# A change to a kernel

A Trainium2 kernel in Tile for eight cores. Each change is traced through the code before it is run; then its result is given, and at the end why.

## The inputs

From the reference program:

~~~python
D_MODEL = 1024
BATCH = 1
SEQ = 1024
DEPTH = 1
SSD_EXPAND = 2
D_INNER = SSD_EXPAND * D_MODEL
SSD_HEAD_DIM = 64
SSD_HEADS = D_INNER // SSD_HEAD_DIM
SSD_GROUPS = 4
SSD_HEADS_PER_GROUP = SSD_HEADS // SSD_GROUPS
SSD_STATE = 128
SSD_CONV = 4
SSD_CHUNK = 128
SSD_CONV_DIM = D_INNER + 2 * SSD_GROUPS * SSD_STATE
MLA_HEADS = 16
MLA_Q_LORA = 256
MLA_KV_LORA = 128
MLA_NOPE = 64
MLA_ROPE = 32
MLA_QK_DIM = MLA_NOPE + MLA_ROPE
MLA_V_DIM = 64
MLA_WIDTH = MLA_HEADS * MLA_V_DIM
ROPE_THETA = 10000.0
ATTN_Q_BLOCK = 128
D_FF = 2816
FFN_CONV = 3
NORM_EPS = 1e-6
OFF_Z = D_INNER
OFF_XBC = OFF_Z + SSD_CONV_DIM
OFF_DT = OFF_XBC + SSD_HEADS
OFF_QA = OFF_DT + MLA_Q_LORA
OFF_KVA = OFF_QA + MLA_KV_LORA
OFF_KR = OFF_KVA + MLA_ROPE
IN_COLS = OFF_KR + 2 * D_MODEL
kernel_name = "hybrid_ssd_mla_gated_convffn"
~~~

The reference program's inputs, by name, type and shape, before any split over the cores:

~~~text
x: bfloat16 [1, 1024, 1024]
norm_mix_g: bfloat16 [1, 1024]
w_in: bfloat16 [1, 1024, 7616]
conv_ssd_w: bfloat16 [1, 4, 3072]
conv_ssd_b: bfloat16 [1, 3072]
dt_bias: bfloat16 [1, 32]
a_log: bfloat16 [1, 32]
d_skip: bfloat16 [1, 32]
ssd_norm_g: bfloat16 [1, 2048]
w_ssd_proj: bfloat16 [1, 2048, 1024]
q_a_norm_g: bfloat16 [1, 256]
w_uq: bfloat16 [1, 256, 1536]
kv_a_norm_g: bfloat16 [1, 128]
w_ukv: bfloat16 [1, 128, 2048]
q_norm_g: bfloat16 [1, 96]
k_norm_g: bfloat16 [1, 96]
w_mla_proj: bfloat16 [1, 1024, 1024]
gate_b: bfloat16 [1, 2048]
w_o: bfloat16 [1, 1024, 1024]
norm_ffn_g: bfloat16 [1, 1024]
w_up: bfloat16 [1, 1024, 5632]
conv_ffn_w: bfloat16 [1, 3, 5632]
conv_ffn_b: bfloat16 [1, 5632]
w_down: bfloat16 [1, 2816, 1024]
~~~

## The kernel

This version passes the check below.

~~~python
import ml_dtypes
import numpy as np
import concourse.bass as bass
from concourse import mybir
A = mybir.AluOpType
AF = mybir.ActivationFunctionType
BF = mybir.dt.bfloat16
F16 = mybir.dt.float16
F32 = mybir.dt.float32
AX = mybir.AxisListType
G8 = [list(range(8))]
NEG = -1.0e30
EPS = 1e-6
SCALE = 96.0 ** -0.5
def input_shard_spec():
    return {"x": (None, ("core_a", "core_b", "hbm"), None)}
def _consts():
    i = np.arange(128)
    ident = np.eye(128, dtype=np.float32)
    triu = (i[:, None] <= i[None, :]).astype(np.float32)
    slow = (i[:, None] > i[None, :]).astype(np.float32)
    mneg = np.where(i[None, :] > i[:, None], NEG, 0.0).astype(np.float32)
    mnegT = np.ascontiguousarray(mneg.T)
    ones = np.ones((128, 128), np.float32)
    return np.concatenate([ident, triu, slow, mneg, mnegT, ones, 2.0 * ident], 1).astype(ml_dtypes.bfloat16)
def _rope():
    inv = (1.0 / (np.float32(10000.0) ** (np.arange(0, 32, 2, dtype=np.float32) / np.float32(32)))).astype(np.float32)
    ang = (np.arange(1024, dtype=np.float32)[:, None] * inv[None, :]).astype(np.float32)
    cs = np.stack([np.cos(ang), np.sin(ang)], 1).astype(np.float32)
    return np.ascontiguousarray(cs.reshape(8, 128, 32).transpose(1, 0, 2).reshape(128, 256))
def _halo():
    m = np.ones((8, 128, 2), np.float32)
    m[0] = 0.0
    return m.reshape(8 * 128, 2)
def kernel(tc, ins, outs):
    nc = tc.nc
    V, S, T, GP = nc.vector, nc.scalar, nc.tensor, nc.gpsimd
    ds = bass.ds
    W = ins["w_in"][0]
    Wk = W.rearrange("(k p) n -> p k n", p=128)
    c_dram = nc.inline_tensor(_consts(), name="c_bf")
    r_dram = nc.inline_tensor(_rope(), name="c_rope")
    h_dram = nc.inline_tensor(_halo(), name="c_halo")
    with tc.sbuf_pool(name="top", bufs=1) as top:
        ps_ctx = tc.psum_pool(name="ps", bufs=1)
        ps = ps_ctx.__enter__()
        def pa(shape, dt=F32, nm="pa"):
            return ps.tile(shape, dt, name=nm, tag="a", bufs=4)
        def pw(shape, dt=F32, nm="pw"):
            return ps.tile(shape, dt, name=nm, tag="w", bufs=2)
        ring_ctx = tc.tile_pool(name="ring", bufs=9)
        ring = ring_ctx.__enter__()
        def slot(shape=(128, 8, 512), dt=BF, nm="wr"):
            return ring.tile(list(shape), dt, name=nm, tag="wr")
        ms_ctx = tc.manual_schedule()
        ms_ctx.__enter__()
        xo = top.tile([128, 1024], BF, name="xo")
        xh = top.tile([2, 1024], BF, name="xh")
        nc.sync.dma_start(out=xo[:], in_=ins["x"][0])
        eps = top.tile([128, 1], F32, name="eps")
        V.memset(eps[:], EPS)
        dum0 = top.tile([128, 1], F32, name="dum0")
        S.activation(dum0[:], eps[:], AF.Square)
        cb = top.tile([128, 896], BF, name="cb")
        nc.sync.dma_start(out=cb[:], in_=c_dram[:, :])
        ident, triu, slow = cb[:, 0:128], cb[:, 128:256], cb[:, 256:384]
        mneg, mnegT, ones, ident2 = cb[:, 384:512], cb[:, 512:640], cb[:, 640:768], cb[:, 768:896]
        pid = nc.sync.partition_id()
        grp = pid // 2
        ve = top.tile([11, 128], BF, name="ve")
        row = lambda n, r: ins[n].rearrange("o (r c) -> (o r) c", c=128)
        nc.scalar.dma_start(out=ve[0:8, :], in_=row("norm_mix_g", 8))
        nc.scalar.dma_start(out=ve[8:10, :], in_=row("q_a_norm_g", 2))
        w448 = slot(nm="w448")
        nc.sync.dma_start(out=w448[:, :, 0:448], in_=Wk[:, :, 5120:5568])
        wx = slot(nm="wx")
        nc.sync.dma_start(out=wx[:, :, 0:256], in_=Wk[:, :, ds(2048 + pid * 256, 256)])
        bcv = top.tile([128, 64 + 192 + 4], BF, name="bcv")
        xs = top.tile([128, 16], BF, name="xs")
        nc.sync.dma_start(out=xs[:], in_=ins["x"][0][126:128, :].flatten().rearrange("(p f) -> p f", p=128))
        cwt = top.tile([5, 512], BF, name="cwt")
        cw, cbias = ins["conv_ssd_w"][0], ins["conv_ssd_b"]
        for (o, n, c0) in ((0, 256, pid * 256), (256, 128, 2048 + grp * 128), (384, 128, 2560 + grp * 128)):
            nc.sync.dma_start(out=cwt[0:4, o : o + n], in_=cw[:, ds(c0, n)])
            nc.sync.dma_start(out=cwt[4:5, o : o + n], in_=cbias[:, ds(c0, n)])
        hTo = top.tile([128, 8, 130], F16, name="hTo")
        vecE = top.tile([128, 11], F32, name="vecE")
        vecC = top.tile([128, 4, 6], F32, name="vecC")
        vecL = top.tile([128, 40], F32, name="vecL")
        gbh = top.tile([128, 16], F32, name="gbh")
        vecF = top.tile([128, 4, 44], F32, name="vecF")
        ts_ = top.tile([128, 8, 130], BF, name="ts_")
        tm_ = top.tile([128, 8, 130], BF, name="tm_")
        yT = top.tile([128, 8, 2, 130], BF, name="yT")
        oT = top.tile([128, 8, 130], BF, name="oT")
        id16 = top.tile([128, 128], F16, name="id16")
        GP.tensor_copy(id16[:], ident)
        p1_ctx = tc.tile_pool(name="p1", bufs=1)
        p1 = p1_ctx.__enter__()
        pA_ctx = tc.tile_pool(name="pA", bufs=1, side="right")
        pA = pA_ctx.__enter__()
        def rsq(out, ms, shape, nm, ms2=None):
            h = p1.tile(shape, F32, name=nm + "m", tag=nm + "m")
            yi = p1.tile(shape, mybir.dt.int32, name=nm + "i", tag=nm + "i")
            t = p1.tile(shape, F32, name=nm + "t", tag=nm + "t")
            y2 = p1.tile(shape, F32, name=nm + "y", tag=nm + "y")
            if ms2 is not None:
                V.tensor_tensor(h[:], ms, ms2, A.add)
                ms = h[:]
            V.tensor_scalar(h[:], ms, 0.5, 0.5 * EPS, A.mult, A.add)
            V.tensor_scalar(yi[:], h[:].bitcast(mybir.dt.int32), -0.5, float(0x5F3759DF - 0x400000), A.mult, A.add)
            y = yi[:].bitcast(F32)
            for o in (y2[:], out):
                if shape[-1] == 1:
                    V.scalar_tensor_tensor(t[:], y, h[:], y, A.mult, A.mult)
                else:
                    V.tensor_tensor(t[:], y, y, A.mult)
                    V.tensor_tensor(t[:], t[:], h[:], A.mult)
                V.scalar_tensor_tensor(o, t[:], 1.5, y, A.subtract, A.mult)
                y = o
        junk = p1.tile([128, 1024], BF, name="junk", tag="cv", bufs=2)
        st = pA.tile([128, 8], F32, name="st")
        xn = p1.tile([128, 1024], F16, name="xn", tag="cv", bufs=2)
        S.activation(junk[:, 0:576], xo[:, 0:576], AF.Square, accum_out=st[:, 0:1], scale=1.0 / 32)
        V.tensor_tensor_reduce(junk[:, 576:1024], xo[:, 576:1024], xo[:, 576:1024], 1.0 / 1024, 0.0, A.mult, A.add, st[:, 6:7])
        nc.scalar.dma_start(out=ve[10:11, :], in_=row("kv_a_norm_g", 1))
        nc.scalar.dma_start(out=bcv[:, 0:32], in_=ins["dt_bias"][0:1, :].partition_broadcast(128))
        nc.scalar.dma_start(out=bcv[:, 32:64], in_=ins["a_log"][0:1, :].partition_broadcast(128))
        rsq(st[:, 1:2], st[:, 0:1], [128, 1], "n0", ms2=st[:, 6:7])
        V.tensor_scalar(xn[:, 0:512], xo[:, 0:512], st[:, 1:2], None, A.mult)
        V.tensor_scalar(xn[:, 512:1024], xo[:, 512:1024], st[:, 1:2], None, A.mult)
        pv = pa([128, 11], BF, "pv")
        T.transpose(pv[:], ve[:], ident[0:11, 0:11])
        V.tensor_copy(vecE[:], pv[:])
        hT = p1.tile([128, 2, 8, 4, 128], F16, name="hT", tag="big16")
        latA = slot((128, 8, 384), F16, nm="latA")
        krA = p1.tile([128, 8, 32], F32, name="krA")
        dtaA = p1.tile([128, 8, 8], F32, name="dtaA")
        xhA = p1.tile([128, 8, 16], BF, name="xhA")
        cc_ctx = tc.collective(replica_groups=G8, shared_outs=[hT[:], latA[:], krA[:], dtaA[:], yT[:], oT[:], xhA[:]], sems=8)
        cc = cc_ctx.__enter__()
        for q in range(2):
            pt = pa([128, 4, 128], F16, "ptx")
            for i in range(4):
                k = q * 4 + i
                T.transpose(pt[:, i, :], xn[:, k * 128 : (k + 1) * 128], id16[:])
            V.tensor_tensor(
                hTo[:, 4 * q : 4 * q + 4, 2:130], pt[:], vecE[:, 4 * q : 4 * q + 4].unsqueeze(2).to_broadcast([128, 4, 128]), A.mult
            )
            cc.remote_dma_broadcast_einops(
                hT[:, q], hTo[:, 4 * q : 4 * q + 4, 2:130], remote_sem=cc.sems[q], repeat="R p k t -> S p R k t"
            )
        cc.wait_inc(cc.sems[0], 16, acquire=[hT[:, 0]])
        cc.wait_inc(cc.sems[1], 16, acquire=[hT[:, 1]])
        pm = pa([128, 448], F32, "pm")
        for k in range(8):
            T.matmul(pm[:], hTo[:, k, 2:130], w448[:, k, 0:448], start=k == 0, stop=k == 7)
        dta = pA.tile([128, 8, 2, 4], F32, name="dta")
        dtr = pA.tile([128, 32], F32, name="dtr")
        dta_a = pA.tile([128, 32], F32, name="dta_a")
        an = pA.tile([128, 32], F32, name="an")
        lat = pA.tile([128, 3, 128], F16, name="lat")
        krs = p1.tile([128, 32], F32, name="krs")
        lt = pA.tile([128, 384], F16, name="lt")
        S.activation(junk[:, 0:256], pm[:, 32:288], AF.Square, accum_out=st[:, 2:3], scale=1.0 / 16)
        S.activation(junk[:, 0:128], pm[:, 288:416], AF.Square, accum_out=st[:, 3:4], scale=128.0 ** -0.5)
        rsq(st[:, 4:6], st[:, 2:4], [128, 2], "n1")
        V.tensor_scalar(lt[:, 0:256], pm[:, 32:288], st[:, 4:5], None, A.mult)
        V.tensor_scalar(lt[:, 256:384], pm[:, 288:416], st[:, 5:6], None, A.mult)
        S.activation(krs[:], pm[:, 416:448], AF.Copy)
        V.tensor_tensor(dtr[:], pm[:, 0:32], bcv[:, 0:32], A.add)
        xc = p1.tile([128, 4, 1024], BF, name="xc")
        PX = {}
        def inproj_mm(m, kh):
            for hf in range(2):
                if kh == 0:
                    PX[m, hf] = pa([128, 512], F32, "px")
                px = PX[m, hf]
                for k in range(4 * kh, 4 * kh + 4):
                    T.matmul(px[:], wx[:, k, m * 128 : (m + 1) * 128], hT[:, k // 4, 4 * hf : 4 * hf + 4, k % 4, :], start=k == 0, stop=k == 7)
        def inproj_ev(m):
            pre = pA.tile([128, 1027], BF, name="pre", tag="pre", bufs=4)
            V.memset(pre[:, 0:3], 0.0)
            for hf in range(2):
                S.activation(pre[:, 3 + 512 * hf : 515 + 512 * hf], PX[m, hf][:], AF.Copy)
            return pre
        def tap3(m, pre):
            cv = p1.tile([128, 1024], F32, name="cv", tag="cv", bufs=2)
            S.activation(cv[:], pre[:, 3:1027], AF.Identity, bias=vecC[:, m, 4:5], scale=vecC[:, m, 3:4])
            return cv
        def tap(m, k, pre, cv):
            V.scalar_tensor_tensor(cv[:], pre[:, k : k + 1024], vecC[:, m, k : k + 1], cv[:], A.mult, A.add)
        def conv(m, pre, cv):
            for k in range(3):
                tap(m, k, pre, cv)
        def csilu(m, cv):
            S.activation(xc[:, m, :], cv[:], AF.Silu)
        pvc = pa([128, 4, 6], BF, "pvc")
        for m in range(4):
            T.transpose(pvc[:, m, 0:5], cwt[:, m * 128 : (m + 1) * 128], ident[0:5, 0:5])
        V.tensor_copy(vecC[:, :, 0:5], pvc[:, :, 0:5])
        dtap = pA.tile([128, 2, 4, 128], BF, name="dtap")
        def pconv(m, pre):
            px = pw([128, 1024], F32, "pcv")
            for hf in range(2):
                for k in range(4):
                    T.matmul(px[:, 512 * hf : 512 * hf + 512], dtap[:, m - 2, k, :], pre[:, 512 * hf + k : 512 * hf + k + 512], start=k == 0, stop=k == 3)
            return px
        def psilu(m, px):
            S.activation(xc[:, m, :], px[:], AF.Silu, bias=vecC[:, m, 4:5])
        inproj_mm(0, 0)
        pl = pa([128, 3, 128], F16, "pl")
        for i in range(3):
            T.transpose(pl[:, i, :], lt[:, i * 128 : (i + 1) * 128], id16[:])
        V.tensor_tensor(lat[:], pl[:], vecE[:, 8:11].unsqueeze(2).to_broadcast([128, 3, 128]), A.mult)
        cc.remote_dma_broadcast_einops(latA[:], lat[:].rearrange("p a b -> p (a b)"), remote_sem=cc.sems[2], repeat="R p f -> S p R f")
        cc.remote_dma_broadcast_einops(krA[:], krs[:], remote_sem=cc.sems[3], repeat="R p f -> S p R f")
        inproj_mm(1, 0)
        S.activation(an[:], bcv[:, 32:64], AF.Exp)
        S.activation(dta_a[:], dtr[:], AF.Abs)
        S.activation(dta_a[:], dta_a[:], AF.Exp, scale=-1.0)
        S.activation(dta_a[:], dta_a[:], AF.Ln, bias=1.0)
        V.scalar_tensor_tensor(
            dta[:, :, 0, :], dtr[:].rearrange("p (s h) -> p s h", s=8), 0.0, dta_a[:].rearrange("p (s h) -> p s h", s=8), A.max, A.add
        )
        V.scalar_tensor_tensor(
            dta[:, :, 1, :], dta[:, :, 0, :], -1.0, an[:].rearrange("p (s h) -> p s h", s=8), A.mult, A.mult
        )
        cc.remote_dma_broadcast_einops(
            dtaA[:], dta[:].rearrange("p s a b -> p s (a b)"), remote_sem=cc.sems[4], rearrange="R p S f -> S p R f"
        )
        cc.remote_dma_broadcast_einops(xhA[:], xs[:], remote_sem=cc.sems[7], repeat="R p f -> S p R f")
        cc.wait_inc(cc.sems[2], 16, acquire=[latA[:]])
        cc.wait_inc(cc.sems[3], 16, acquire=[krA[:]])
        cc.wait_inc(cc.sems[4], 16, acquire=[dtaA[:]])
        cc.wait_inc(cc.sems[7], 16, acquire=[xhA[:]])
        for e in range(2):
            GP.tensor_tensor(
                dtap[:, e], ident.unsqueeze(1).to_broadcast([128, 4, 128]), vecC[:, 2 + e, 0:4].unsqueeze(2).to_broadcast([128, 4, 128]), A.mult
            )
        inproj_mm(0, 1)
        p0 = inproj_ev(0)
        inproj_mm(1, 1)
        q1_ = inproj_ev(1)
        order = p1.tile([1, 8], F32, name="order")
        nc.sync.dma_start(out=order[:, 0:4].bitcast(F16), in_=hT[0:1, 0, 7, 0, 0:8])
        wuq = pA.tile([128, 2, 192], BF, name="wuq")
        wukv = pA.tile([128, 256], BF, name="wukv")
        nc.sync.dma_start(out=wuq[:], in_=ins["w_uq"][0].rearrange("(k p) n -> p k n", p=128)[:, :, ds(pid * 192, 192)])
        nc.sync.dma_start(out=wukv[:], in_=ins["w_ukv"][0][:, ds(pid * 256, 256)])
        nc.sync.dma_start(out=bcv[:, 64:160], in_=ins["q_norm_g"][0:1, :].partition_broadcast(128))
        nc.sync.dma_start(out=bcv[:, 160:256], in_=ins["k_norm_g"][0:1, :].partition_broadcast(128))
        rp = top.tile([128, 8, 2, 16], F32, name="rp")
        nc.sync.dma_start(out=rp[:].rearrange("p a b c -> p (a b c)"), in_=r_dram[:, :])
        order2 = p1.tile([1, 8], F32, name="order2")
        nc.sync.dma_start(out=order2[:], in_=dtaA[0:1, 7, :])
        nc.sync.dma_start(out=wx[:, :, 256:384], in_=Wk[:, :, ds(4096 + grp * 128, 128)])
        nc.sync.dma_start(out=wx[:, :, 384:512], in_=Wk[:, :, ds(4608 + grp * 128, 128)])
        for r in range(2):
            nc.sync.dma_start(out=xh[r : r + 1, :].rearrange("r (q f) -> r q f", f=16), in_=xhA[64 * r : 64 * r + 64, ds((pid + 7) % 8, 1), :])
        wz = slot((128, 8, 256), nm="wz")
        nc.sync.dma_start(out=wz[:], in_=Wk[:, :, ds(pid * 256, 256)])
        nc.sync.dma_start(out=bcv[:, 256:260], in_=ins["d_skip"][0:1, ds(pid * 4, 4)].partition_broadcast(128))
        vl1 = top.tile([40, 128], BF, name="vl1")
        nc.sync.dma_start(out=vl1[0:16, :], in_=row("ssd_norm_g", 16))
        nc.sync.dma_start(out=vl1[16:24, :], in_=row("norm_ffn_g", 8))
        nc.sync.dma_start(out=vl1[24:40, :], in_=row("gate_b", 16))
        hm = top.tile([128, 2], F32, name="hm")
        nc.sync.dma_start(out=hm[:], in_=h_dram[ds(pid * 128, 128), :])
        vl2 = top.tile([88, 128], BF, name="vl2")
        vl3 = top.tile([88, 128], BF, name="vl3")
        cfw = ins["conv_ffn_w"][0].rearrange("k (t c) -> (k t) c", c=128)
        nc.sync.dma_start(out=vl2[:], in_=cfw[0:88, :])
        nc.sync.dma_start(out=vl3[0:44, :], in_=cfw[88:132, :])
        nc.sync.dma_start(out=vl3[44:88, :], in_=row("conv_ffn_b", 44))
        def wchunk(src):
            t = slot()
            for s in range(2):
                nc.sync.dma_start(out=t[:, s * 4 : s * 4 + 4, :], in_=src[:, s * 4 : s * 4 + 4, :])
            return t
        qa = slot((128, 8, 2, 96), F32, nm="qa")
        ka = slot((128, 8, 2, 96), F32, nm="ka")
        wg = [wchunk(Wk[:, :, 5568 + 512 * i : 5568 + 512 * (i + 1)]) for i in range(4)]
        v1 = p1.tile([128, 8, 2, 66], BF, name="v1")
        qb = pA.tile([128, 8, 2, 96], F16, name="qb")
        kb_ = pA.tile([128, 8, 2, 98], F16, name="kb_")
        GP.memset(v1[:], 1.0)
        GP.memset(kb_[:, :, :, 96:98], 32.0)
        tabs = pA.tile([128, 2, 4, 8, 16], F32, name="tabs")
        gqk = pA.tile([128, 64], F32, name="gqk")
        for e in range(1, -1, -1):
            for i, (cs, g) in enumerate(((0, 0), (1, 1), (1, 0), (0, 1))):
                o = 64 + 96 * e + 64 + 16 * g
                GP.tensor_tensor(tabs[:, e, i], rp[:, :, cs, :], bcv[:, o : o + 16].unsqueeze(1).to_broadcast([128, 8, 16]), A.mult)
        GP.tensor_tensor(gqk[:], bcv[:, 64:128], bcv[:, 160:224], A.mult)
        def qkv(R):
            pq = pa([128, 448], F32, "pq")
            for k in range(2):
                T.matmul(pq[:, 0:192], latA[:, R, k * 128 : (k + 1) * 128], wuq[:, k, :], start=k == 0, stop=k == 1)
            T.matmul(pq[:, 192:448], latA[:, R, 256:384], wukv[:], start=True, stop=True)
            kv = pq[:, 192:448].rearrange("p (h d) -> p h d", h=2)
            S.activation(qa[:, R, :, :], pq[:, 0:192].rearrange("p (h d) -> p h d", h=2), AF.Copy)
            S.activation(v1[:, R, :, 0:64], kv[:, :, 64:128], AF.Copy)
            V.tensor_copy(ka[:, R, :, 0:64], kv[:, :, 0:64])
        for h in range(2):
            GP.tensor_copy(ka[:, :, h, 64:96], krA[:])
        kro = pA.tile([128, 8, 32], F32, name="kro")
        qro = pA.tile([128, 8, 2, 32], F32, name="qro")
        ta = pA.tile([128, 8, 2, 16], F32, name="ta")
        tb = pA.tile([128, 8, 2, 16], F32, name="tb")
        ssq = p1.tile([128, 2, 16], F32, name="ssq")
        rr = p1.tile([128, 2, 16], F32, name="rr")
        def krope():
            for (o, i1, i2, op) in ((0, 0, 1, A.subtract), (16, 2, 3, A.add)):
                GP.tensor_tensor(ta[:, :, 0], krA[:, :, 0:16], tabs[:, 1, i1], A.mult)
                GP.tensor_tensor(tb[:, :, 0], krA[:, :, 16:32], tabs[:, 1, i2], A.mult)
                GP.tensor_tensor(kro[:, :, o : o + 16], ta[:, :, 0], tb[:, :, 0], op)
        def qrope():
            bq = lambda i: tabs[:, 0, i].unsqueeze(2).to_broadcast([128, 8, 2, 16])
            for (o, i1, i2, op) in ((0, 0, 1, A.subtract), (16, 2, 3, A.add)):
                GP.tensor_tensor(ta[:], qa[:, :, :, 64:80], bq(i1), A.mult)
                GP.tensor_tensor(tb[:], qa[:, :, :, 80:96], bq(i2), A.mult)
                GP.tensor_tensor(qro[:, :, :, o : o + 16], ta[:], tb[:], op)
        def stats(e, src):
            for hf in range(2):
                sq = pA.tile([128, 8, 96], F32, name="sq", tag="sq", bufs=2)
                S.activation(sq[:], src[:, 4 * hf : 4 * hf + 4].rearrange("p r h d -> p (r h) d"), AF.Square, scale=96.0 ** -0.5)
                V.reduce_sum(ssq[:, e, 8 * hf : 8 * hf + 8], sq[:], axis=AX.X)
        krope()
        for R in range(8):
            qkv(R)
        qrope()
        stats(0, qa)
        stats(1, ka)
        v0 = tap3(0, p0)
        conv(0, p0, v0)
        kas = ka[:].rearrange("p r h d -> p (r h) d")
        GP.tensor_tensor(kas[:, :, 0:64], kas[:, :, 0:64], gqk[:].unsqueeze(1).to_broadcast([128, 16, 64]), A.mult)
        w1_ = tap3(1, q1_)
        ms_ctx.__exit__(None, None, None)
        ms_ctx = tc.manual_schedule(engines={mybir.EngineType.Pool, mybir.EngineType.SP, mybir.EngineType.PE})
        ms_ctx.__enter__()
        inproj_mm(2, 0)
        inproj_mm(2, 1)
        p2_ = inproj_ev(2)
        csilu(0, v0)
        inproj_mm(3, 0)
        inproj_mm(3, 1)
        rsq(rr[:], ssq[:], [128, 2, 16], "n3")
        V.tensor_scalar(rr[:, 1], rr[:, 1], SCALE, None, A.mult)
        r3 = lambda e: rr[:, e, :].unsqueeze(2)
        GP.tensor_tensor(
            qb[:].rearrange("p r h d -> p (r h) d")[:, :, 64:96], qro[:].rearrange("p r h d -> p (r h) d"), r3(0).to_broadcast([128, 16, 32]), A.mult
        )
        GP.tensor_tensor(
            kb_[:, :, :, 64:96],
            kro[:].unsqueeze(2).to_broadcast([128, 8, 2, 32]),
            rr[:, 1, :].rearrange("p (r h) -> p r h", h=2).unsqueeze(3).to_broadcast([128, 8, 2, 32]),
            A.mult,
        )
        V.tensor_tensor(
            qb[:].rearrange("p r h d -> p (r h) d")[:, :, 0:64], qa[:].rearrange("p r h d -> p (r h) d")[:, :, 0:64], r3(0).to_broadcast([128, 16, 64]), A.mult
        )
        V.tensor_tensor(kb_[:].rearrange("p r h d -> p (r h) d")[:, :, 0:64], kas[:, :, 0:64], r3(1).to_broadcast([128, 16, 64]), A.mult)
        px2 = pconv(2, p2_)
        p3_ = inproj_ev(3)
        px3 = pconv(3, p3_)
        psilu(2, px2)
        psilu(3, px3)
        qT = [p1.tile([97, 1024], F16, name="qT%d" % h) for h in range(2)]
        kT = [p1.tile([97, 1024], F16, name="kT%d" % h) for h in range(2)]
        def tpose(src, dst, h, nd, hf, eng):
            p = pa([97, 4, 128], F16, "ptq")
            for i in range(4):
                T.transpose(p[0:nd, i, :], src[:, 4 * hf + i, h, 0:nd], id16[:])
            o = dst[h][0:nd, 512 * hf : 512 * hf + 512]
            i_ = p[0:nd].rearrange("p a b -> p (a b)")
            if eng == 0:
                V.tensor_copy(o, i_)
            else:
                S.activation(o, i_, AF.Copy)
        zs = p1.tile([128, 8, 256], BF, name="zs")
        def zstep(R):
            pz = pa([128, 2, 256], F32, "pz")
            for r in range(2):
                for k in range(8):
                    T.matmul(pz[:, r, :], hT[:, k // 4, R + r, k % 4, :], wz[:, k, :], start=k == 0, stop=k == 7)
            zt = p1.tile([128, 2, 256], BF, name="zt", tag="zt", bufs=2)
            S.activation(zt[:], pz[:], AF.Tanh, scale=0.5)
            V.scalar_tensor_tensor(zs[:, R : R + 2, :], zt[:], 1.0, pz[:], A.add, A.mult)
        sth = p1.tile([2, 4], F32, name="sth")
        xhn = pA.tile([2, 1024], F16, name="xhn", tag="pre", bufs=4)
        S.activation(xhn[:], xh[:], AF.Square, accum_out=sth[:, 0:1], scale=1.0 / 32)
        rsq(sth[:, 1:2], sth[:, 0:1], [2, 1], "n2")
        V.tensor_scalar(xhn[:], xh[:], sth[:, 1:2], None, A.mult)
        conv(1, q1_, w1_)
        zstep(0)
        for h in range(2):
            tpose(qb, qT, h, 96, 0, 1)
            tpose(kb_, kT, h, 97, 0, 0)
        csilu(1, w1_)
        for h in range(2):
            tpose(qb, qT, h, 96, 1, 1)
            tpose(kb_, kT, h, 97, 1, 0)
        pth = pa([128, 8, 2], F16, "pth")
        for k in range(8):
            T.transpose(pth[:, k, :], xhn[:, k * 128 : (k + 1) * 128], id16[0:2, 0:2])
        V.tensor_tensor(hTo[:, :, 0:2], pth[:], vecE[:, 0:8].unsqueeze(2).to_broadcast([128, 8, 2]), A.mult)
        ms_ctx.__exit__(None, None, None)
        ms_ctx = tc.manual_schedule(engines={mybir.EngineType.SP, mybir.EngineType.Pool})
        ms_ctx.__enter__()
        pA_ctx.__exit__(None, None, None)
        ringB_ctx = tc.tile_pool(name="ringB", bufs=4, side="right", reuse_waits="tile")
        ringB = ringB_ctx.__enter__()
        wur = ins["w_up"][0].rearrange("(k p) n -> p k n", p=128)
        wdr = ins["w_down"][0].rearrange("(k p) n -> p k n", p=128)
        wq = []
        def upload(ch, pool):
            wu = pool.tile([128, 8, 512], BF, name="wr", tag="wr")
            nc.sync.dma_start(out=wu[:, :, 0:256], in_=wur[:, :, ch * 256 : ch * 256 + 256])
            nc.sync.dma_start(out=wu[:, :, 256:512], in_=wur[:, :, 2816 + ch * 256 : 2816 + ch * 256 + 256])
            wq.append(wu)
        mx = p1.tile([128, 2, 8], F32, name="mx")
        mq = p1.tile([128, 2, 8], F16, name="mq")
        def A1(h, j):
            nk = (j + 1) * 128
            s1 = pw([128, 1024], F32, "s1")
            for c0 in range(0, nk, 512):
                c1 = min(nk, c0 + 512)
                last = c1 == nk
                T.matmul(s1[:, c0:c1], qT[h][0:96, j * 128 : (j + 1) * 128], kT[h][0:96, c0:c1], start=True, stop=not last)
                if last:
                    T.matmul(s1[:, nk - 128 : nk], ident, mneg, start=False, stop=True)
            V.reduce_max(mx[:, h, j : j + 1], s1[:, 0:nk], axis=AX.X)
        def A2(h, hf):
            hs = slice(4 * hf, 4 * hf + 4)
            V.tensor_scalar(mq[:, h, hs], mx[:, h, hs], -1.0 / 32, None, A.mult)
            p = pa([1, 4, 128], F16, "pmq")
            for i in range(4):
                T.transpose(p[:, i, :], mq[:, h, 4 * hf + i : 4 * hf + i + 1], id16[:])
            S.activation(qT[h][96:97, 512 * hf : 512 * hf + 512], p[:].rearrange("p a b -> p (a b)"), AF.Copy)
        PT = {}
        def A3(h, hf, kb2):
            if kb2 == 0:
                if hf == 0:
                    PT[h, 0] = p1.tile([128, 4, 512], BF, name="PT0", tag="cv", bufs=2)
                elif h == 0:
                    pt1 = p1.tile([128, 2, 8, 512], BF, name="PT1", tag="big16")
                    PT[0, 1], PT[1, 1] = pt1[:, 0], pt1[:, 1]
            P = PT[h, hf]
            s2 = pw([128, 2, 512], F32, "s2")
            for e in range(2):
                kb = 2 * kb2 + e
                o = max(0, (kb - 4 * hf) * 128)
                dg = kb >= 4 * hf
                T.matmul(s2[:, e, o:512], kT[h][0:97, kb * 128 : (kb + 1) * 128], qT[h][0:97, 512 * hf + o : 512 * hf + 512], start=True, stop=not dg)
                if dg:
                    T.matmul(s2[:, e, o : o + 128], ident, mnegT, start=False, stop=True)
                    S.activation(P[:, kb, o:512], s2[:, e, o:512], AF.Exp)
            if 2 * kb2 < 4 * hf:
                S.activation(P[:, 2 * kb2 : 2 * kb2 + 2, :], s2[:], AF.Exp)
        ob = p1.tile([128, 8, 130], BF, name="ob")
        def A4(j):
            hf, jj = j // 4, j % 4
            po = pa([128, 2, 66], F32, "po")
            for h in range(2):
                for kb in range(j + 1):
                    T.matmul(po[:, h, 0:65], PT[h, hf][:, kb, jj * 128 : jj * 128 + 128], v1[:, kb, h, 0:65], start=kb == 0, stop=kb == j)
            rc = p1.tile([128, 2, 1], F32, name="rc", tag="rc", bufs=2)
            V.reciprocal(rc[:], po[:, :, 64:65])
            ot = p1.tile([128, 2, 64], BF, name="ot", tag="ot", bufs=2)
            V.tensor_tensor(ot[:], po[:, :, 0:64], rc[:].to_broadcast([128, 2, 64]), A.mult)
            return ot
        def A5(j, ot):
            pto = pa([128, 128], BF, "pto")
            T.transpose(pto[:], ot[:].rearrange("p a b -> p (a b)"), ident)
            S.activation(ob[:, j, 2:130], pto[:], AF.Copy)
            S.activation(ob[:, (j + 1) % 8, 0:2], pto[:, 126:128], AF.Copy)
        def gate(m):
            pg = pa([128, 130], F32, "pg")
            for k in range(8):
                T.matmul(pg[:], wg[m // 4][:, k, (m % 4) * 128 : (m % 4) * 128 + 128], hTo[:, k, :], start=k == 0, stop=k == 7)
            dst = ts_[:, m, :] if m < 8 else tm_[:, m - 8, :]
            S.activation(dst, pg[:], AF.Tanh, bias=gbh[:, m : m + 1], scale=0.5)
        ab = p1.tile([128, 8, 4], BF, name="ab")
        ec = p1.tile([128, 3, 8, 4], F32, name="ec")
        yb = p1.tile([128, 8, 2, 130], BF, name="yb")
        sf = p1.tile([128, 256], F32, name="sf")
        dD = p1.tile([128, 4, 128], BF, name="dD")
        dsk = p1.tile([128, 4], F32, name="dsk")
        def h4(ap):
            return ap.rearrange("p (h d) -> p h d", h=4)
        def bd(ap):
            return ap.unsqueeze(2).to_broadcast([128, 4, 64])
        D = {}
        def B0():
            GP.tensor_copy(ab[:], dtaA[:, :, 4:8])
            pc = pa([128, 3, 32], F32, "pc")
            abf = ab[:].rearrange("p a b -> p (a b)")
            T.matmul(pc[:, 0, :], triu, abf, start=True, stop=True)
            T.matmul(pc[:, 1, :], slow, abf, start=True, stop=True)
            T.matmul(pc[:, 2, :], ones, abf, start=True, stop=True)
            S.activation(ec[:].rearrange("p a b c -> p a (b c)"), pc[:], AF.Exp)
        def B1a(c):
            wt = p1.tile([128, 4, 128], BF, name="wt", tag="wt", bufs=2)
            GP.tensor_tensor(
                wt[:], triu.unsqueeze(1).to_broadcast([128, 4, 128]), dtaA[:, c, 4:8].unsqueeze(2).to_broadcast([128, 4, 128]), A.mult
            )
            D["wt", c] = wt
        def B1b(c):
            cs = slice(c * 128, (c + 1) * 128)
            pt = pa([128, 3, 128], BF, "pxt")
            for i in range(3):
                T.transpose(pt[:, i, :], xc[:, i, cs], ident)
            xbt = p1.tile([128, 3, 128], BF, name="xbt", tag="xbt", bufs=2)
            S.activation(xbt[:], pt[:], AF.Copy)
            xt = xbt[:, 0:2, :].rearrange("p a b -> p (a b)")
            xdt = p1.tile([128, 256], BF, name="xdt", tag="xdt", bufs=2)
            V.tensor_tensor(h4(xdt[:]), h4(xt), bd(dtaA[:, c, 0:4]), A.mult)
            D["x", c] = (xbt, xt, xdt)
            if c < 7:
                xde = p1.tile([128, 256], BF, name="xde", tag="xde", bufs=2)
                GP.tensor_tensor(h4(xde[:]), h4(xdt[:]), bd(ec[:, 1, c, :]), A.mult)
                D["xde", c] = xde
        def B2(c):
            cs = slice(c * 128, (c + 1) * 128)
            pseg = pa([128, 512], F32, "pseg")
            T.matmul(pseg[:], slow, D["wt", c][:].rearrange("p a b -> p (a b)"), start=True, stop=True)
            et = p1.tile([128, 4, 128], BF, name="et", tag="et", bufs=2)
            S.activation(et[:].rearrange("p a b -> p (a b)"), pseg[:], AF.Exp)
            psc = pa([128, 128], F32, "psc")
            T.matmul(psc[:], xc[:, 2, cs], xc[:, 3, cs], start=True, stop=True)
            sc = p1.tile([128, 128], BF, name="sc", tag="sc", bufs=2)
            V.tensor_tensor(sc[:], psc[:], triu, A.mult)
            mt = p1.tile([128, 4, 128], BF, name="mt", tag="mt", bufs=2)
            V.tensor_tensor(mt[:], et[:], sc[:].unsqueeze(1).to_broadcast([128, 4, 128]), A.mult)
            D["mt", c] = mt
        def B2s(c):
            if c == 7:
                return
            pst = pa([128, 256], F32, "pst")
            T.matmul(pst[:], D["x", c][0][:, 2, :], D["xde", c][:], start=True, stop=True)
            sbp = p1.tile([128, 256], BF, name="sbp", tag="sbp", bufs=2)
            if c == 0:
                V.tensor_copy(sf[:], pst[:])
            else:
                V.tensor_tensor(sf[:], sf[:], pst[:], A.add)
            GP.tensor_copy(sbp[:], sf[:])
            if c < 6:
                GP.tensor_tensor(h4(sf[:]), h4(sf[:]), bd(ec[:, 2, c + 1, :]), A.mult)
            D["s", c + 1] = sbp
        def B3(c):
            cs = slice(c * 128, (c + 1) * 128)
            _, xt, xdt = D["x", c]
            mt = D["mt", c]
            py = pa([128, 2, 256], F32, "py")
            if c > 0:
                T.matmul(py[:, 1, :], xc[:, 3, cs], D["s", c][:], start=True, stop=True)
            for h in range(4):
                hs = slice(h * 64, (h + 1) * 64)
                T.matmul(py[:, 0, hs], dD[:, h, :], xt[:, hs], start=True, stop=False)
                T.matmul(py[:, 0, hs], mt[:, h, :], xdt[:, hs], start=False, stop=True)
            yt = p1.tile([128, 256], F32, name="yt", tag="yt", bufs=2)
            if c > 0:
                V.tensor_tensor(h4(yt[:]), h4(py[:, 1, :]), bd(ec[:, 0, c, :]), A.mult)
                V.tensor_tensor(yt[:], yt[:], py[:, 0, :], A.add)
                yin = yt[:]
            else:
                yin = py[:, 0, :]
            yg = p1.tile([128, 256], BF, name="yg", tag="yg", bufs=2)
            V.scalar_tensor_tensor(yg[:], yin, 0.5, zs[:, c, :], A.mult, A.mult)
            D["yg", c] = yg
        def B4(c):
            pty = pa([128, 2, 128], BF, "pty")
            for t in range(2):
                T.transpose(pty[:, t, :], D["yg", c][:, t * 128 : (t + 1) * 128], ident)
            S.activation(yb[:, c, :, 2:130], pty[:], AF.Copy)
            S.activation(yb[:, (c + 1) % 8, :, 0:2], pty[:, :, 126:128], AF.Copy)
        pv1 = pa([128, 40], BF, "pv1")
        T.transpose(pv1[:], vl1[:], ident[0:40, 0:40])
        V.tensor_copy(vecL[:], pv1[:])
        GP.tensor_scalar(gbh[:], vecL[:, 24:40], 0.5, None, A.mult)
        pv2 = pa([128, 2, 88], BF, "pv2")
        T.transpose(pv2[:, 0, :], vl2[:], ident[0:88, 0:88])
        T.transpose(pv2[:, 1, :], vl3[:], ident[0:88, 0:88])
        V.tensor_copy(vecF[:].rearrange("p a b -> p (a b)"), pv2[:].rearrange("p a b -> p (a b)"))
        GP.tensor_copy(dsk[:], bcv[:, 256:260])
        GP.tensor_tensor(dD[:], ident.unsqueeze(1).to_broadcast([128, 4, 128]), dsk[:].unsqueeze(2).to_broadcast([128, 4, 128]), A.mult)
        wmr = ins["w_mla_proj"][0].rearrange("(k p) n -> p k n", p=128)
        wm = [wchunk(wmr[:, :, nn * 512 : nn * 512 + 512]) for nn in range(2)]
        for ch in range(4):
            upload(ch, ringB)
        wsr = ins["w_ssd_proj"][0].rearrange("(k p) n -> p k n", p=128)
        ws = [wchunk(wsr[:, kk * 8 : kk * 8 + 8, nn * 512 : nn * 512 + 512]) for kk in range(2) for nn in range(2)]
        wor = ins["w_o"][0].rearrange("(k p) n -> p k n", p=128)
        wo = [wchunk(wor[:, :, nn * 512 : nn * 512 + 512]) for nn in range(2)]
        att = []
        add = lambda f, *a: att.append((f, a))
        for i in range(4):
            add(A1, 0, i)
        add(A2, 0, 0)
        for i in range(4):
            add(A1, 1, i)
        add(A2, 1, 0)
        for i in range(4, 8):
            add(A1, 0, i)
        add(A3, 0, 0, 0)
        add(A1, 1, 4)
        add(A3, 0, 0, 1)
        add(A1, 1, 5)
        add(A2, 0, 1)
        add(A1, 1, 6)
        add(A3, 1, 0, 0)
        add(A1, 1, 7)
        add(A3, 1, 0, 1)
        add(A2, 1, 1)
        OT = {}
        def A4s(j):
            OT[j] = A4(j)
        def A5s(j):
            A5(j, OT[j])
        for i in range(4):
            add(A3, 0, 1, i)
            add(A4s, i)
            if i > 0:
                add(A5s, i - 1)
        for i in range(4):
            add(A3, 1, 1, i)
            if i == 0:
                add(A5s, 3)
        for i in range(4, 8):
            add(A4s, i)
            if i > 4:
                add(A5s, i - 1)
        add(A5s, 7)
        ssd = []
        adds = lambda f, *a: ssd.append((f, a))
        adds(B0)
        adds(B1a, 0)
        adds(B1b, 0)
        adds(B1a, 1)
        adds(B2, 0)
        for c in range(8):
            adds(B2s, c)
            if c < 7:
                adds(B1b, c + 1)
            if c < 6:
                adds(B1a, c + 2)
            adds(B3, c)
            if c < 7:
                adds(B2, c + 1)
            if c > 0:
                adds(B4, c - 1)
        adds(B4, 7)
        fill = [(gate, (m,)) for m in range(4)]
        late = [(gate, (m,)) for m in range(4, 7)]
        allw = []
        zl = [(zstep, (r,)) for r in range(2, 8, 2)]
        for lst, span, off in ((att, 0.95, 0.0), (ssd, 0.96, 0.03), (zl, 0.5, 0.02), (fill, 0.9, 0.1), (late, 0.1, 1.0)):
            n = len(lst)
            for i, s in enumerate(lst):
                allw.append((off + span * i / n, s))
        allw.sort(key=lambda t: t[0])
        if True:
            for _, (f, a) in allw:
                f(*a)
                if f is A5s and a[0] == 7:
                    cc.remote_dma_broadcast_einops(oT[:], ob[:], remote_sem=cc.sems[5], rearrange="R p S f -> S p R f")
            cc.remote_dma_broadcast_einops(
                yT[:].rearrange("p a b c -> p a (b c)"), yb[:].rearrange("p a b c -> p a (b c)"), remote_sem=cc.sems[6], rearrange="R p S f -> S p R f"
            )
            ms_ctx.__exit__(None, None, None)
            ms_ctx = tc.manual_schedule()
            ms_ctx.__enter__()
            for m in range(7, 12):
                gate(m)
            cc.wait_inc(cc.sems[5], 16, acquire=[oT[:]])
            cc.wait_inc(cc.sems[6], 16, acquire=[yT[:]])
        cc_ctx.__exit__(None, None, None)
        p1_ctx.__exit__(None, None, None)
        with tc.tile_pool(name="p2", bufs=1, reuse_waits="tile") as p2, tc.tile_pool(name="ring2", bufs=3, reuse_waits="tile") as ring2:
            def download(kk, nn, pool):
                n = min(8, 22 - kk * 8)
                t = pool.tile([128, 8, 512], BF, name="wr", tag="wr")
                nc.sync.dma_start(out=t[:, 0:n, :], in_=wdr[:, kk * 8 : kk * 8 + n, nn * 512 : nn * 512 + 512])
                return t
            ysq = p2.tile([128, 16, 130], BF, name="ysq", tag="ysq")
            m2a = p2.tile([128, 8, 130], F32, name="m2a")
            rs = p2.tile([128, 4, 130], BF, name="rs")
            lnt = p2.tile([128, 4, 130], F32, name="lnt")
            yn = p2.tile([128, 16, 130], BF, name="yn")
            mix = p2.tile([128, 8, 130], BF, name="mix")
            x1 = p2.tile([128, 8, 130], BF, name="x1")
            x1q = p2.tile([128, 8, 130], BF, name="x1q")
            h2 = p2.tile([128, 8, 130], BF, name="h2")
            r2 = p2.tile([128, 130], BF, name="r2")
            r2l = p2.tile([128, 130], F32, name="r2l")
            act = p2.tile([128, 22, 128], BF, name="act")
            yo = p2.tile([128, 1024], BF, name="yo")
            yall = p2.tile([128, 8, 1024], BF, name="yall")
            for ch in range(4, 7):
                upload(ch, ring2)
            yTf = yT[:].rearrange("p a b c -> p (a b) c")
            pss = pw([128, 2, 512], F32, "pss")
            for g in range(4):
                sl = slice(4 * g, 4 * g + 4)
                if g % 2 == 0:
                    S.activation(ysq[:, sl, :], yTf[:, sl, :], AF.Square)
                else:
                    V.tensor_tensor(ysq[:, sl, :], yTf[:, sl, :], yTf[:, sl, :], A.mult)
            for m in range(12, 16):
                gate(m)
            dum = p2.tile([128, 1], F32, name="dum")
            S.activation(dum[:], eps[:], AF.Ln)
            for g in range(4):
                for i in range(4):
                    T.matmul(pss[:, g // 2, (g % 2) * 130 : (g % 2) * 130 + 130], ones, ysq[:, 4 * g + i, :], start=i == 0, stop=i == 3)
            S.activation(lnt[:].rearrange("p (a b) c -> p a (b c)", a=2), pss[:, :, 0:260], AF.Ln, bias=eps[:], scale=1.0 / 512)
            S.activation(rs[:], lnt[:], AF.Exp, scale=-0.5)
            for k in range(16):
                V.tensor_scalar(yn[:, k, :], yTf[:, k, :], vecL[:, k : k + 1], None, A.mult)
            for m in range(8):
                pys = pa([128, 130], F32, "pym")
                for k in range(8):
                    T.matmul(pys[:], wm[m // 4][:, k, (m % 4) * 128 : (m % 4) * 128 + 128], oT[:, k, :], start=k == 0, stop=k == 7)
                if m < 4:
                    V.scalar_tensor_tensor(m2a[:, m, :], tm_[:, m, :], 1.0, pys[:], A.add, A.mult)
                else:
                    g = m - 4
                    V.tensor_tensor(
                        yn[:, 4 * g : 4 * g + 4, :], yn[:, 4 * g : 4 * g + 4, :], rs[:, g, :].unsqueeze(1).to_broadcast([128, 4, 130]), A.mult
                    )
                    V.scalar_tensor_tensor(m2a[:, m, :], tm_[:, m, :], 1.0, pys[:], A.add, A.mult)
            for m in range(8):
                nn, mc = m // 4, slice((m % 4) * 128, (m % 4) * 128 + 128)
                pys = pa([128, 130], F32, "pys")
                for k in range(16):
                    T.matmul(pys[:], ws[(k // 8) * 2 + nn][:, k % 8, mc], yn[:, k, :], start=k == 0, stop=k == 15)
                m1 = p2.tile([128, 130], F32, name="m1", tag="m1", bufs=2)
                V.scalar_tensor_tensor(m1[:], ts_[:, m, :], 1.0, pys[:], A.add, A.mult)
                GP.tensor_tensor(mix[:, m, :], m1[:], m2a[:, m, :], A.add)
            S.activation(dum[:], eps[:], AF.Sqrt)
            hu = p2.tile([128, 8, 130], BF, name="hu", tag="ysq")
            pss2 = pa([128, 130], F32, "pss2")
            for m in range(8):
                nn, mc = m // 4, slice((m % 4) * 128, (m % 4) * 128 + 128)
                px = pw([128, 130], F32, "pxo")
                T.matmul(px[:], wo[nn][:, 0, mc], mix[:, 0, :], start=True, stop=False)
                T.matmul(px[:, 2:130], xo[:, m * 128 : (m + 1) * 128], ident2, start=False, stop=False)
                T.matmul(px[:, 0:2], xh[:, m * 128 : (m + 1) * 128], ident2[0:2, 0:2], start=False, stop=False)
                for k in range(1, 8):
                    T.matmul(px[:], wo[nn][:, k, mc], mix[:, k, :], start=False, stop=k == 7)
                S.activation(x1q[:, m, :], px[:], AF.Square, scale=0.5)
                V.tensor_scalar(x1[:, m, :], px[:], 0.5, None, A.mult)
                V.tensor_scalar(hu[:, m, :], x1[:, m, :], vecL[:, 16 + m : 17 + m], None, A.mult)
                if m > 0:
                    T.matmul(pss2[:], ones, x1q[:, m - 1, :], start=m == 1, stop=False)
            T.matmul(pss2[:], ones, x1q[:, 7, :], start=False, stop=True)
            NU = 3
            def up_mm(i, src):
                wu, e = wq[i // 2], i % 2
                pu = ps2.tile([128, 2, 130], F32, name="pu", tag="u", bufs=8)
                for gv in range(2):
                    for k in range(8):
                        T.matmul(pu[:, gv, :], wu[:, k, gv * 256 + e * 128 : gv * 256 + e * 128 + 128], src[:, k, :], start=k == 0, stop=k == 7)
                return pu
            CV = {}
            def up_ev(i, u):
                cvs = []
                for gv in range(2):
                    mi = i + 22 * gv
                    cvt = p2.tile([128, 128], F32, name="cvt%d" % gv, tag="cvt%d" % gv, bufs=4)
                    S.activation(cvt[:], u[:, gv, 2:130], AF.Identity, bias=vecF[:, 3, mi : mi + 1], scale=vecF[:, 2, mi : mi + 1])
                    cvs.append(cvt)
                for tap in (1, 0):
                    for gv in range(2):
                        mi, cvt = i + 22 * gv, cvs[gv]
                        V.scalar_tensor_tensor(cvt[:], u[:, gv, tap : tap + 128], vecF[:, tap, mi : mi + 1], cvt[:], A.mult, A.add)
                CV[i] = cvs
                if i > 0:
                    up_fin(i - 1)
            def up_fin(i):
                sg = p2.tile([128, 128], F32, name="sg", tag="sg", bufs=3)
                S.activation(sg[:], CV[i][0][:], AF.Silu)
                if i == 21:
                    V.tensor_tensor(act[:, i, :], sg[:], CV[i][1][:], A.mult)
                else:
                    GP.tensor_tensor(act[:, i, :], sg[:], CV[i][1][:], A.mult)
            S.activation(r2l[:], pss2[:], AF.Sqrt, bias=eps[:], scale=1.0 / 1024)
            V.reciprocal(r2l[:], r2l[:])
            V.tensor_copy(r2[:], r2l[:])
            S.activation(dum[:], eps[:], AF.Silu)
            ps_ctx.__exit__(None, None, None)
            ps2_ctx = tc.psum_pool(name="ps2", bufs=1, reuse_waits="tile")
            ps2 = ps2_ctx.__enter__()
            PU = [up_mm(i, hu) for i in range(NU)]
            V.tensor_tensor(r2[:, 0:2], r2[:, 0:2], hm[:], A.mult)
            for q in range(2):
                V.tensor_tensor(
                    h2[:, 4 * q : 4 * q + 4, :], hu[:, 4 * q : 4 * q + 4, :], r2[:].unsqueeze(1).to_broadcast([128, 4, 130]), A.mult
                )
            ms_ctx.__exit__(None, None, None)
            for ch in range(7, 9):
                upload(ch, ring)
            wd = [download(0, 0, ring)]
            for ch in range(9, 11):
                upload(ch, ring)
            wd += [download(kk, nn, ring) for nn in range(2) for kk in range(3) if kk + nn]
            ms_ctx = tc.manual_schedule()
            ms_ctx.__enter__()
            for i in range(NU):
                u = p2.tile([128, 2, 130], F32, name="ur", tag="ur", bufs=2)
                V.tensor_tensor(u[:], PU[i][:], r2[:].unsqueeze(1).to_broadcast([128, 2, 130]), A.mult)
                up_ev(i, u)
            def down_mm(pd, o, n, k0, k1, c0=0):
                w3 = wd[3 * (o // 512) : 3 * (o // 512) + 3]
                oo = o % 512
                for k in range(k0, k1):
                    T.matmul(pd[:, c0 : c0 + n], act[:, k, :], w3[k // 8][:, k % 8, oo : oo + n], start=k == 0, stop=k == 21)
                    if k == 0:
                        for m in range(n // 128):
                            T.matmul(pd[:, c0 + m * 128 : c0 + (m + 1) * 128], x1[:, o // 128 + m, 2:130], ident, start=False, stop=False)
            for i in range(NU, 22):
                up_ev(i, up_mm(i, h2))
            up_fin(21)
            with tc.collective(replica_groups=G8, shared_outs=[yall[:]], sems=4) as cc:
                pi = 0
                for di, (po, pn, cuts) in enumerate(((0, 512, (256, 256)), (512, 384, (384,)), (896, 128, (128,)))):
                    pd = ps2.tile([128, pn], F32, name="pd%d" % di, tag="u", bufs=8)
                    down_mm(pd, po, pn, 0, 22)
                    o = po
                    for n in cuts:
                        S.activation(yo[:, o : o + n], pd[:, o - po : o - po + n], AF.Copy)
                        cc.remote_dma_broadcast_einops(
                            yall[:, :, o : o + n], yo[:, o : o + n], remote_sem=cc.sems[pi], repeat="R p f -> S p R f"
                        )
                        cc.wait_inc(cc.sems[pi], 16, acquire=[yall[:, :, o : o + n]])
                        nc.sync.dma_start(
                            out=outs[0][0].rearrange("(r p) f -> p r f", p=128)[:, :, o : o + n], in_=yall[:, :, o : o + n]
                        )
                        o += n
                        pi += 1
            ms_ctx.__exit__(None, None, None)
            ps2_ctx.__exit__(None, None, None)
        ringB_ctx.__exit__(None, None, None)
        ring_ctx.__exit__(None, None, None)
~~~

## The check

Each version is built for the chip and then run in the instruction-level simulator with its race detector on. The run must end, and the outputs must be finite and agree with the reference within bounds. A version can fail by a data race, a semaphore race, a deadlock, NaN or inf, wrong values, a read of memory that it has not written, or a refusal by the build. The simulator fills memory that was never written with NaN and refuses most reads of bytes that still belong to an earlier tile. Tile gives a tile its slot at its first write; tiles of one tag take their slots in the order in which the code first writes them, while other ready work may be reordered; a deadlock over slots is found when the kernel is built. The race detector takes semaphore waits and drains, with what follows from them, as order. Queue order serves between TensorE's matmuls and transposes, except in the row-tile case below; on another engine it does not order a compute instruction's write after an earlier compute instruction's read, whatever the distance. It also counts as data races, when nothing orders them, two engines on one PSUM bank and 32-partition quadrant, reads included; two matmuls from different row tiles of one tiling mode into one bank and quadrant; and two Pool instructions in which different Q7 cores both read or both write the same 16 partitions, the cores being counted from each operand's start partition. A wait on an engine's compute instruction covers its earlier compute instructions. Most reads of SBUF or PSUM bytes last written under another tensor's name are refused, padding included.

## Change 1, to the kernel above

~~~diff
--- before.py
+++ after.py
@@ -71,18 +71,19 @@
         row = lambda n, r: ins[n].rearrange("o (r c) -> (o r) c", c=128)
         nc.scalar.dma_start(out=ve[0:8, :], in_=row("norm_mix_g", 8))
         nc.scalar.dma_start(out=ve[8:10, :], in_=row("q_a_norm_g", 2))
+        nc.scalar.dma_start(out=ve[10:11, :], in_=row("kv_a_norm_g", 1))
         w448 = slot(nm="w448")
         nc.sync.dma_start(out=w448[:, :, 0:448], in_=Wk[:, :, 5120:5568])
         wx = slot(nm="wx")
         nc.sync.dma_start(out=wx[:, :, 0:256], in_=Wk[:, :, ds(2048 + pid * 256, 256)])
         bcv = top.tile([128, 64 + 192 + 4], BF, name="bcv")
-        xs = top.tile([128, 16], BF, name="xs")
-        nc.sync.dma_start(out=xs[:], in_=ins["x"][0][126:128, :].flatten().rearrange("(p f) -> p f", p=128))
         cwt = top.tile([5, 512], BF, name="cwt")
         cw, cbias = ins["conv_ssd_w"][0], ins["conv_ssd_b"]
         for (o, n, c0) in ((0, 256, pid * 256), (256, 128, 2048 + grp * 128), (384, 128, 2560 + grp * 128)):
             nc.sync.dma_start(out=cwt[0:4, o : o + n], in_=cw[:, ds(c0, n)])
             nc.sync.dma_start(out=cwt[4:5, o : o + n], in_=cbias[:, ds(c0, n)])
+        xs = top.tile([128, 16], BF, name="xs")
+        nc.sync.dma_start(out=xs[:], in_=ins["x"][0][126:128, :].flatten().rearrange("(p f) -> p f", p=128))
         hTo = top.tile([128, 8, 130], F16, name="hTo")
         vecE = top.tile([128, 11], F32, name="vecE")
         vecC = top.tile([128, 4, 6], F32, name="vecC")
@@ -123,7 +124,6 @@
         xn = p1.tile([128, 1024], F16, name="xn", tag="cv", bufs=2)
         S.activation(junk[:, 0:576], xo[:, 0:576], AF.Square, accum_out=st[:, 0:1], scale=1.0 / 32)
         V.tensor_tensor_reduce(junk[:, 576:1024], xo[:, 576:1024], xo[:, 576:1024], 1.0 / 1024, 0.0, A.mult, A.add, st[:, 6:7])
-        nc.scalar.dma_start(out=ve[10:11, :], in_=row("kv_a_norm_g", 1))
         nc.scalar.dma_start(out=bcv[:, 0:32], in_=ins["dt_bias"][0:1, :].partition_broadcast(128))
         nc.scalar.dma_start(out=bcv[:, 32:64], in_=ins["a_log"][0:1, :].partition_broadcast(128))
         rsq(st[:, 1:2], st[:, 0:1], [128, 1], "n0", ms2=st[:, 6:7])
@@ -195,10 +195,6 @@
                 tap(m, k, pre, cv)
         def csilu(m, cv):
             S.activation(xc[:, m, :], cv[:], AF.Silu)
-        pvc = pa([128, 4, 6], BF, "pvc")
-        for m in range(4):
-            T.transpose(pvc[:, m, 0:5], cwt[:, m * 128 : (m + 1) * 128], ident[0:5, 0:5])
-        V.tensor_copy(vecC[:, :, 0:5], pvc[:, :, 0:5])
         dtap = pA.tile([128, 2, 4, 128], BF, name="dtap")
         def pconv(m, pre):
             px = pw([128, 1024], F32, "pcv")
@@ -234,11 +230,15 @@
         cc.wait_inc(cc.sems[3], 16, acquire=[krA[:]])
         cc.wait_inc(cc.sems[4], 16, acquire=[dtaA[:]])
         cc.wait_inc(cc.sems[7], 16, acquire=[xhA[:]])
+        inproj_mm(0, 1)
+        pvc = pa([128, 4, 6], BF, "pvc")
+        for m in range(4):
+            T.transpose(pvc[:, m, 0:5], cwt[:, m * 128 : (m + 1) * 128], ident[0:5, 0:5])
+        V.tensor_copy(vecC[:, :, 0:5], pvc[:, :, 0:5])
         for e in range(2):
             GP.tensor_tensor(
                 dtap[:, e], ident.unsqueeze(1).to_broadcast([128, 4, 128]), vecC[:, 2 + e, 0:4].unsqueeze(2).to_broadcast([128, 4, 128]), A.mult
             )
-        inproj_mm(0, 1)
         p0 = inproj_ev(0)
         inproj_mm(1, 1)
         q1_ = inproj_ev(1)
@@ -739,7 +739,7 @@
                 m1 = p2.tile([128, 130], F32, name="m1", tag="m1", bufs=2)
                 V.scalar_tensor_tensor(m1[:], ts_[:, m, :], 1.0, pys[:], A.add, A.mult)
                 GP.tensor_tensor(mix[:, m, :], m1[:], m2a[:, m, :], A.add)
-            S.activation(dum[:], eps[:], AF.Sqrt)
+            S.activation(dum[:], eps[:], AF.Silu)
             hu = p2.tile([128, 8, 130], BF, name="hu", tag="ysq")
             pss2 = pa([128, 130], F32, "pss2")
             for m in range(8):
@@ -786,10 +786,8 @@
                     V.tensor_tensor(act[:, i, :], sg[:], CV[i][1][:], A.mult)
                 else:
                     GP.tensor_tensor(act[:, i, :], sg[:], CV[i][1][:], A.mult)
-            S.activation(r2l[:], pss2[:], AF.Sqrt, bias=eps[:], scale=1.0 / 1024)
-            V.reciprocal(r2l[:], r2l[:])
-            V.tensor_copy(r2[:], r2l[:])
-            S.activation(dum[:], eps[:], AF.Silu)
+            S.activation(r2l[:], pss2[:], AF.Identity, bias=eps[:], scale=1.0 / 1024)
+            GP.tensor_scalar(r2[:], r2l[:], -0.5, None, A.pow)
             ps_ctx.__exit__(None, None, None)
             ps2_ctx = tc.psum_pool(name="ps2", bufs=1, reuse_waits="tile")
             ps2 = ps2_ctx.__enter__()
~~~

### Trace

1. Hunks.
- `ve[10:11]` load moves earlier on the scalar queue; the `xs` load moves after the six `cwt` loads on sync. Same tiles and shapes.
- The `pvc` block (PSUM tag "a", `bufs=4`; writes `vecC[:, :, 0:5]`) moves from before `inproj_mm(0, 0)` to after `inproj_mm(0, 1)`; the `dtap` products now follow it.
- The `dum` warm-up becomes Silu.
- `r2` comes from Identity into `r2l`, then Pool `pow` -0.5; the Sqrt, reciprocal, copy and second Silu warm-up go.

2. Does a reader of `ve` or `xs` overtake its load? `T.transpose(pv[:], ve[:], ...)` reads all 11 rows, written by three DMAs traced earlier. `xs` is read by the broadcast on `cc.sems[7]`, long after. `cwt` is still loaded before `pvc`. Tile's tracked dependencies cover all three, and no wait left with the moved lines.

3. Does anything read `vecC` before its new write? `dtap` comes right after the copy, `tap3(0, p0)` and `psilu` far later. `inproj_mm` and `inproj_ev` use no `vecC`. No read moved ahead.

4. Tag "a" slots, in first-write order after the change: pv, ptx, ptx, pm, px(0,0), px(0,1), pl, px(1,0), px(1,1), pvc. `inproj_mm(0, 0)` makes two px tiles, half accumulated (k 0..3). `pl` takes a third slot and is freed by the `lat` product. `inproj_mm(1, 0)` makes two more. `inproj_mm(0, 1)` makes none (`if kh == 0`). At `pvc`, px(0,0), px(0,1), px(1,0) and px(1,1) are all live: four tiles in four slots. In the old place `pvc` was written before any px and freed by its own copy.

5. Who can free a slot for `pvc`? px(1,*) still needs `inproj_mm(1, 1)`, which follows `pvc` on TensorE under full `manual_schedule`. px(0,*) has its last matmul before `pvc`, so only the readers in `inproj_ev(0)` remain: `S.activation(pre[:, 3 + 512 * hf : ...], PX[m, hf][:], AF.Copy)`.

6. Can those activations run while TensorE stands at `pvc`? The ScalarE work before them (`an`, `dta_a`) needs no `pvc`. Their destination is `pre`, whose first write in code is `V.memset(pre[:, 0:3], 0.0)`. In VectorE's order that memset follows `V.tensor_copy(vecC[:, :, 0:5], pvc[:, :, 0:5])`, which needs the `pvc` transposes. If `pre` gets its slot at that memset, the ring is: pvc transpose → slot of px(0,0) → ScalarE copy into `pre` → memset of `pre` → copy of `pvc` → pvc transpose.

7. Is there an escape? The memset covers columns 0..2 and the copies 3..514 and 515..1026, so no byte overlap orders them. If the ScalarE copy could itself be the first write that opens `pre`, px(0,0) would be freed and `pvc` could follow. But the slot comes at the first write, and in code that is the memset; the copies are later writes to a tile with no address yet. No printed line lets ScalarE open the tile. The ring most probably stands, and a slot cycle is found at build. It is not certain.

8. The remaining hunks. `GP.tensor_scalar(r2[:], r2l[:], -0.5, None, A.pow)` reads SBUF fp32 and writes SBUF bf16, so Pool touches no PSUM; PSUM is read by ScalarE only. The value is (mean + eps)^-0.5, equal to the old sqrt and reciprocal. `r2l` is fully written before, and the later `r2[:, 0:2]` product on VectorE is a tracked cross-engine dependency. The Trainium skill does not say whether Pool accepts `pow`, so a small build risk stays.

9. Does the earlier Silu warm-up break a table? The loop after it uses Square, and the statistic uses Identity. The ScalarE page says cheap functions such as copy and identity are filler in every set, and that the back end puts a load before an activation that needs one. Values are safe.

10. Weighing: the load moves and the Silu warm-up close, and the pow product closes on values. The likely fault is `pvc` asking for a fifth slot of tag "a" while its release waits, through `pre`, on VectorE work queued behind `pvc`. It would be met at build, before any race or value. The forecast is a deadlock, with a real chance of passing if the disjoint ScalarE write may open `pre`.

Verdict before the run: it deadlocks (chance of passing: 39 in 100).

### Result

The version was refused by the build.

~~~text
AssertionError: tensor_scalar on nc.gpsimd: op0=pow and op1=bypass must each be one of bypass, add, subtract, mult, max, min, is_equal, is_gt, is_ge, is_le, is_lt, the Pool engine's TENSOR_SCALAR op set (neuron-cc: NCC_IXCG966 "Instruction engine check failed (Pool)"; a bit-vector op pair is a Vector-engine-only form there, NCC_IBIR766). not_equal and the bit-vector ops run on nc.vector.tensor_scalar; divide, pow, mod and abs_max on neither engine's tensor_scalar
~~~

## Trying a fix

The message says that `tensor_scalar` on `nc.gpsimd` got op0=pow and op1=bypass. The changed line `GP.tensor_scalar(r2[:], r2l[:], -0.5, None, A.pow)` is the only such call. It also says that neither engine's `tensor_scalar` takes pow, so naming VectorE would be refused too. A repair has to supply (mean + eps)^-0.5 from allowed ops without bringing back Sqrt. The arithmetic of `rsq` does so: an integer seed and two Newton steps on VectorE. Its tiles come from `p1`, closed by then, so the steps go into `lnt`, whose last reader is the Exp into `rs`. The refusal came before scheduling, so the slot ring of steps 5 to 7 is untested and likely; `inproj_ev(0)` is moved ahead of `pvc`, which stays after `inproj_mm(0, 1)`.

~~~diff
--- before.py
+++ after.py
@@ -232,4 +232,5 @@
         cc.wait_inc(cc.sems[7], 16, acquire=[xhA[:]])
         inproj_mm(0, 1)
+        p0 = inproj_ev(0)
         pvc = pa([128, 4, 6], BF, "pvc")
         for m in range(4):
@@ -240,5 +241,4 @@
                 dtap[:, e], ident.unsqueeze(1).to_broadcast([128, 4, 128]), vecC[:, 2 + e, 0:4].unsqueeze(2).to_broadcast([128, 4, 128]), A.mult
             )
-        p0 = inproj_ev(0)
         inproj_mm(1, 1)
         q1_ = inproj_ev(1)
@@ -788,5 +788,10 @@
                     GP.tensor_tensor(act[:, i, :], sg[:], CV[i][1][:], A.mult)
             S.activation(r2l[:], pss2[:], AF.Identity, bias=eps[:], scale=1.0 / 1024)
-            GP.tensor_scalar(r2[:], r2l[:], -0.5, None, A.pow)
+            V.tensor_scalar(r2l[:], r2l[:], 0.5, None, A.mult)
+            V.tensor_scalar(lnt[:, 0, :].bitcast(mybir.dt.int32), r2l[:].bitcast(mybir.dt.int32), -0.5, float(0x5F3759DF - 0x400000), A.mult, A.add)
+            for ya, yb_ in ((lnt[:, 0, :], lnt[:, 1, :]), (lnt[:, 1, :], r2[:])):
+                V.tensor_tensor(lnt[:, 2, :], ya, ya, A.mult)
+                V.tensor_tensor(lnt[:, 2, :], lnt[:, 2, :], r2l[:], A.mult)
+                V.scalar_tensor_tensor(yb_, lnt[:, 2, :], 1.5, ya, A.subtract, A.mult)
             ps_ctx.__exit__(None, None, None)
             ps2_ctx = tc.psum_pool(name="ps2", bufs=1, reuse_waits="tile")
~~~

No pow is left. Each Newton step flips the sign, so after two steps `r2` is positive, and its error lies well below bf16 rounding. `lnt` adds no SBUF. With `inproj_ev(0)` first, its memset and copies free px(0,0) and px(0,1) without waiting for `pvc`, so at most four tag "a" tiles are live. The remaining risks are the integer view of a `lnt` slice as an output and an unseen order fault in the moved loads. A pass is likely. Chance of passing: 87 in 100.

The patched version passed the check.

The run confirms that the build takes this patch and that the check passes; the patched version was not run on a chip. It cures the refusal. The cost is eight VectorE instructions where the change had one on Pool. The move of `inproj_ev(0)` was tested by no run alone, guards against a ring that no message reported, and likely adds more order than needed. Ln and then Exp with scale -0.5, as for `rs`, would also avoid pow; it was not run.

## Why change 1 failed

The rule that decides is the build's own, printed in its message: both ops of a Pool `tensor_scalar` must come from a fixed set. bypass is in that set, so the first op alone breaks the rule. Operands, dtypes and memory are not what it objects to. Before the change, `r2` came from a Sqrt activation, `V.reciprocal(r2l[:], r2l[:])` and `V.tensor_copy(r2[:], r2l[:])`, so no ALU op of this kind was involved.

On a chip. The build refuses this version, so no program exists and nothing reaches a chip.

The trace in hindsight. Step 8 reached the deciding line, then set it aside with "a small build risk stays". It checked memory, dtype and value but left the legality of the op in Pool's `tensor_scalar` open. The printed code showed that this form was new: every `GP.tensor_scalar` or `V.tensor_scalar` in the first kernel uses mult or mult with add, and pow stands nowhere there. That warranted more weight, though it did not prove a refusal.

Steps 6, 7 and 10 made a deadlock the forecast. The count in step 4 is right: four px tiles are live when `pvc` needs a slot. Step 7 assumed that only the memset could open `pre`. Likely the ScalarE copies, whose columns are disjoint from the memset's, are not held behind it, a way out that step 7 itself raised and rejected. The message reports no deadlock, and the patched version moves `inproj_ev(0)` ahead of `pvc`, so its pass does not settle the point.

To carry over. When a change puts a new ALU op into a `tensor_scalar` on Pool or VectorE, as either of its two ops, check that op against the set this instruction form accepts on that engine, apart from the legality of its operands. By the message, neither engine's `tensor_scalar` takes pow, while an integer seed and two Newton steps built from mult, add and subtract passed.
